# A change to a kernel

A Trainium2 kernel in raw Bass. Each change is traced through the code before it is run; then its result is given, and at the end why.

## The inputs

From the reference program:

~~~python
D_MODEL = 1024
BATCH = 1
SEQ = 512
DEPTH = 2
DEC_BATCH = 8
DEC_SEQ = 1
PAST_LEN = 2048
PAGE_SIZE = 128
EPS = 1e-6
N_SUB = 3
MACARON_W = 0.5
D_FF = 2816
HG_HEADS = 8
HG_KEY = 128
HG_VAL = 128
HG_WIDTH = HG_HEADS * HG_VAL
HG_CHUNK = 64
SSM_HEADS = 16
SSM_HEAD_DIM = 64
SSM_INNER = SSM_HEADS * SSM_HEAD_DIM
SSM_GROUPS = 4
SSM_STATE = 128
SSM_CONV = 4
SSM_CONV_CH = SSM_INNER + 2 * SSM_GROUPS * SSM_STATE
SSM_CHUNK = 64
AB_SIZES = (HG_HEADS * HG_KEY, HG_HEADS * HG_KEY, HG_WIDTH, HG_WIDTH, SSM_INNER, SSM_CONV_CH, SSM_HEADS)
AB_IN = sum(AB_SIZES)
AB_OUT = HG_WIDTH + SSM_INNER
MLA_HEADS = 16
MLA_Q_RANK = 512
MLA_KV_RANK = 256
MLA_NOPE = 128
MLA_ROPE = 64
MLA_V = 128
MLA_SCALE = (MLA_NOPE + MLA_ROPE) ** -0.5
ROPE_THETA = 10000.0
Q_BLOCK = 128
kernel_name = "hgrn2_ssd_mla_macaron_adaln_step"
F32 = jnp.float32
~~~

The reference program's inputs, by name, type and shape:

~~~text
x_prompt: float32 [1, 512, 1024]
x_sample: float32 [8, 1, 1024]
c_prompt: float32 [1, 1024]
c_sample: float32 [8, 1024]
state_hgrn: float32 [8, 8, 128, 128]
state_ssm: float32 [8, 16, 128, 64]
state_conv: float32 [8, 3, 2048]
cache_ckv: float32 [160, 128, 256]
cache_kpe: float32 [160, 128, 64]
page_table: int32 [8, 16]
ada_w: float32 [2, 1024, 9216]
ada_b: float32 [2, 9216]
norm_pre: float32 [2, 3, 1024]
norm_post: float32 [2, 3, 1024]
ffn_wg: float32 [2, 2, 1024, 2816]
ffn_wu: float32 [2, 2, 1024, 2816]
ffn_wd: float32 [2, 2, 2816, 1024]
w_in_ab: float32 [1024, 7184]
w_out_ab: float32 [2048, 1024]
hg_lb_logits: float32 [3, 1024]
hg_norm: float32 [1024]
ssm_conv_w: float32 [4, 2048]
ssm_conv_b: float32 [2048]
ssm_dt_bias: float32 [16]
ssm_a_log: float32 [16]
ssm_d: float32 [16]
ssm_norm: float32 [1024]
mla_w_dq: float32 [1024, 512]
mla_g_q: float32 [512]
mla_w_uq: float32 [512, 3072]
mla_w_dkv: float32 [1024, 320]
mla_g_kv: float32 [256]
mla_w_uk: float32 [256, 16, 128]
mla_w_uv: float32 [256, 16, 128]
mla_w_o: float32 [2048, 1024]
~~~

## The kernel

This version passes the check below. Parts that the changes do not touch are left out, as marked.

~~~python
from contextlib import ExitStack
import numpy as np
# ... lines 3 to 8 stand in the diff
AX_X = mybir.AxisListType.X
P = 128
D = 1024
DC = D // P
NP_ = 512
NB = 8
T = NP_ + NB
HT = T // 2
FC = 2816 // P
NSEQ = 1 + NB
# ... lines 19 to 21 left out
NCH = NP_ // CH
LEVELS = (64, 32, 16, 8, 4, 2, 1)
HG = 8
# ... lines 25 to 28 left out
RC = 2
ROPE = 64
# ... lines 31 to 33 left out
QR_ = 32
QUARTERS = P // QR_
PAGE_W = 4 * PAGE + 64
# ... lines 37 to 54 stand in the diff
    put("reset", np.tile((np.arange(NP_) % CH != 0), (P, 1)))
    sel = np.zeros((NB, NB, P))
    sel[np.arange(NB), np.arange(NB)] = 1
    put("sel", sel)
    sel16 = np.zeros((16, 16, P))
    sel16[np.arange(16), np.arange(16)] = 1
    put("sel16", sel16)
    put("causal", (r[:, None] <= r[None, :]).astype(np.float32))
    put("neg", np.where(r[None, :] <= r[:, None], 0.0, NEG))
    half = ROPE // 2
    inv = (10000.0 ** (-np.arange(half, dtype=np.float32) / half)).astype(np.float32)
    pos = np.concatenate([np.arange(NP_), np.full(NB, PAST)]).astype(np.float32)
    ang = (inv[:, None] * pos[None]).astype(np.float32)
    put("cos", np.tile(np.cos(ang), (4, 1)))
    put("sin", np.concatenate([-np.sin(ang), np.sin(ang)] * 2))
    perm = np.zeros((P, P))
    perm[(r // ROPE) * ROPE + (r + half) % ROPE, r] = 1
    put("perm", perm)
    put("fold", (r[:, None] % QR_ == r[None, :] % QR_).astype(np.float32))
    own = np.full((QR_, NB, NB), NEG)
    own[:, np.arange(NB), np.arange(NB)] = 0
    put("own", own)
    masks = np.zeros((P, len(LEVELS), P), np.int32)
# ... lines 78 to 84 stand in the diff
    LOADS["mod"] = 0
    n = NMOD // 3
    for layer in range(2):
        for sub in range(3):
            s = layer * 3 + sub
            if sub != 1:
                LOADS["up", s] = n
# ... lines 92 to 104 left out
            LOADS["down", s] = n
# ... lines 106 to 108 left out
def build_program(nc, A, O):
    ctx = ExitStack()
# ... lines 111 to 124 stand in the diff
        GM = sb("post_scale", [P, DC, NSEQ])
        CS = sb("silu_c", [P, DC, QR_])
        W = sb("weight_ring", [P, 2, WS * P])
        AD = sb("ada_chunks", [P, 3 * DC * P])
# ... lines 129 to 138 stand in the diff
                self.t, self.at = t, start
            def take(self, *shape, rows=P):
                n = int(np.prod(shape))
                ap = self.t[0:rows, self.at:self.at + n]
                self.at += n
                assert self.at <= self.t.shape[1], self.at
                if len(shape) == 1:
                    return ap
# ... lines 147 to 155 stand in the diff
        ar = Arena(BIG)
        OC = ar.take(16, T)
# ... lines 158 to 171 left out
        VS = ar.take(P, rows=NB)
        AT = ar.take(NCH, P)
# ... lines 174 to 180 stand in the diff
        ar = Arena(BIG, mix0)
        CW = ar.take(SG_, 4, 5)
# ... lines 183 to 209 left out
        EA = ar.take(GH, NB)
        SS = ar.take(NCH, GH, HD)
# ... lines 212 to 218 stand in the diff
        SUU = CV[:, 0:2, :]
        ar = Arena(BIG, mix0)
# ... lines 221 to 223 left out
        KPE = ar.take(T)
# ... lines 225 to 231 left out
        QR = ar.take(T)
        QP = ar.take(T)
        QN = ar.take(2, T)
# ... lines 235 to 239 left out
        SNB = ar.take(2, 4)
        SRS = ar.take(2, 4)
        SRI = ar.take(2, 4)
        ar = Arena(BIG, mla0)
# ... lines 244 to 246 left out
        PTO = ar.take(QR_, rows=NB)
        DST = ar.take(8)
        ROW = ar.take(QR_ + P, rows=1)
# ... lines 250 to 257 stand in the diff
        TABLE = sb("page_table", [1, NB * NPAGE], I32)
        stage_done = sem("stage_done")
        const_in = sem("const_in")
        wait_passed = sem("wait_passed")
        w_arrived = [sem("w_arrived0"), sem("w_arrived1")]
        w_free = sem("w_free")
        ada_arrived = sem("ada_arrived")
        mod_ready = sem("mod_ready")
        mod_sums = sem("mod_sums")
        mod_copied = sem("mod_copied")
        pre_sq = sem("pre_sq")
        sums_ready = sem("sums_ready")
        var_ready = sem("var_ready")
# ... lines 271 to 277 stand in the diff
        y_taken = sem("y_taken")
        out_stored = sem("out_stored")
        c_exp = sem("c_exp")
        N_FENCES = 32
        vec_in = sem("vec_in")
# ... lines 283 to 359 left out
        m_cks = sem("m_cks")
# ... lines 361 to 395 left out
        def fencer(eng):
            state = [0]
            def fence():
                state[0] += 1
                eng.drain().then_inc(stage_done, 1)
                eng.wait_ge(stage_done, 3 * state[0])
            return fence
        def pair(bank, cols=HT, rows=P):
            return PS[0:rows, bank:bank + 2, 0:cols]
        def two(ap):
            return ap.rearrange("p (a b) -> p a b", a=2)
        def apart(eng):
            eng.sem_inc(wait_passed, 1)
        def w_ready(pe, base, i, jj):
# ... lines 410 to 419 stand in the diff
            sp.dma_start(NPRE[:, :, :], A["norm_pre"]).then_inc(const_in, 16)
            sp.dma_start(NPOST[:, :, :], A["norm_post"]).then_inc(const_in, 16)
            sp.dma_start(TABLE[:, :], A["page_table"]).then_inc(const_in, 16)
            def load(base, i, jj, tiles, src):
                slot = (base + jj) % 2
                sp.wait_ge(w_free, i * 2 + (base + jj + 1))
                sp.dma_start(W[:, slot, 0:tiles * P], src).then_inc(w_arrived[slot], 16)
            def ffn_up(s, f):
                base = LOADS["up", s]
                with sp.Fori(0, FC // 2) as i:
                    for jj in range(2):
                        load(base, i, jj, 2 * DC, A["ffn_gu"][i * 2 + (f * FC + jj)])
            def down(s, src, tiles, first):
                base = LOADS["down", s]
                with sp.Fori(0, DC // 2) as i:
                    for jj in range(2):
                        load(base, i, jj, tiles, src[i * 2 + (first + jj)])
                        if s < 5:
                            sp.wait_ge(mod_sums, i * 2 + ((s + 1) * 8 + jj + 1))
                            sp.dma_start(AD[:, :], A["ada_w"][i * 2 + ((s + 1) * 8 + jj)]).then_inc(ada_arrived, 16)
# ... lines 440 to 442 left out
            for layer in range(2):
# ... lines 444 to 453 left out
                else:
                    base = LOADS["latent"]
# ... lines 456 to 461 left out
                    with sp.Fori(0, NB // 2) as b:
                        for bb in range(2):
                            sp.wait_ge(k_free[bb], b + 1)
                            for pg in range(NPAGE):
                                page = sp.value_load(TABLE[0:1, bass.ds(b * (2 * NPAGE) + (bb * NPAGE + pg), 1)],
                                                     min_val=0, max_val=A["pages"].shape[0] - 1)
                                sp.dma_start(PAGES[bb][pg], A["pages"][page]).then_inc(k_in[bb], 16)
# ... lines 469 to 471 left out
                ffn_up(layer * 3 + 2, layer * 2 + 1)
                down(layer * 3 + 2, A["ffn_wd"], FC, (layer * 2 + 1) * DC)
        @block.gpsimd
        def _(pool):
            pool.sem_inc(s_stored, 1)
            pool.sem_inc(st_ok, 1)
# ... lines 478 to 483 stand in the diff
                pool.dma_start(S0, A["state_hgrn"][h]).then_inc(s_loaded, 16)
                pool.wait_ge(h_s, h + 1)
# ... lines 486 to 491 left out
                pool.sem_inc(s_stored, 1)
            pool.wait_ge(stage_done, 3 * 8)
            for dst, name in ((CW, "conv_w"), (DSK, "ssm_d"), (SNW, "ssm_norm"), (DTW, "w_dt"), (SMS[:, 0:2], "ssm_small")):
                pool.dma_start(dst, A[name]).then_inc(g_in, 16)
            with pool.Fori(0, SG_) as g:
                pool.wait_ge(g_done, g + 1)
                apart(pool)
                pool.dma_start(STC, A["state_conv"][g]).then_inc(st_in, 16)
                pool.dma_start(SM0, A["state_ssm"][g]).then_inc(st_in, 16)
# ... lines 501 to 512 left out
                pool.wait_ge(st_out, g * 80 + 80)
                pool.sem_inc(st_ok, 1)
# ... lines 515 to 520 stand in the diff
            pool.wait_ge(out_stored, 32 * HG + 32)
            pool.wait_ge(stage_done, 3 * N_FENCES)
            pool.dma_start(O["y"], X[:, :, :]).then_inc(out_stored, 16)
            pool.wait_ge(out_stored, 32 * HG + 48)
        @block.tensor
        def _(pe):
            fence = fencer(pe)
            pe.sem_inc(w_free, 2)
            def product(bank, weights, moving, rows=P):
                n = len(weights)
                for k in range(n):
                    for hf in range(2):
                        last = pe.matmul(PS[0:rows, bank + hf, 0:HT], weights[k], moving[k][:, hf * HT:(hf + 1) * HT],
                                         start=(k == 0), stop=(k == n - 1))
# ... lines 535 to 540 stand in the diff
                for k in range(DC):
                    q = k % QUARTERS
                    last = pe.matmul(PS[q * QR_:(q + 1) * QR_, 4, 0:3 * P], CS[:, k, :],
                                     weights[:, k * 3 * P:(k + 1) * 3 * P], start=(k < 4), stop=(k >= 4))
                last.then_inc(mod_sums, 1)
            def mod_fold(s, i, jj):
                pe.wait_ge(mod_copied, i * 2 + (s * 8 + jj + 1))
                for c in range(3):
                    last = pe.matmul(PS[:, 5, c * NSEQ:(c + 1) * NSEQ], MS[:, c * P:(c + 1) * P],
                                     const("fold")[:, 0:NSEQ], start=True, stop=True)
                last.then_inc(mod_ready, 1)
            def modulation():
                with pe.Fori(0, NMOD // 6) as i:
                    for jj in range(2):
                        slot = w_ready(pe, LOADS["mod"], i, jj)
                        mod_sums_of(W[:, slot, :])
                        mod_fold(0, i, jj)
                fence()
            def pre_norm(s):
                pe.wait_ge(pre_sq, DC * (s + 1))
                product(0, [ONES] * DC, rows_of(Y, DC)).then_inc(sums_ready, 1)
                fence()
# ... lines 563 to 577 stand in the diff
                with pe.Fori(0, DC // 2) as i:
                    for jj in range(2):
                        slot = w_ready(pe, base, i, jj)
                        if s < 5:
                            pe.wait_ge(ada_arrived, i * 32 + (16 * (8 * s + jj + 1)))
                            mod_sums_of(AD)
                        pe.wait_ge(y_taken, i * 2 + (s * DC + jj + 1))
                        product(2 * jj, tiles(slot, 0, nk), rows_of(src, nk)).then_inc(y_ready, 1)
                        if s < 5:
                            mod_fold(s + 1, i, jj)
                fence()
            def hgrn():
                fence()
                with pe.Fori(0, HG) as h:
                    pe.wait_ge(h_done, h + 1)
                    slot = w_ready(pe, LOADS["hgrn"], h, 0)
                    product(0, tiles(slot, 0, DC), rows_of(H, DC)).then_inc(h_proj, 1)
                    product(2, tiles(slot, DC, DC), rows_of(H, DC)).then_inc(h_proj, 1)
                    slot = w_ready(pe, LOADS["hgrn"], h, 1)
                    product(4, tiles(slot, DC, DC), rows_of(H, DC)).then_inc(h_proj, 1)
# ... lines 598 to 646 left out
            def ssm():
# ... lines 648 to 656 left out
                with pe.Fori(0, SG_) as g:
                    pe.wait_ge(g_done, g + 1)
                    slot = w_ready(pe, LOADS["ssm"], g, 0)
                    for c in range(3):
                        product(2 * c, tiles(slot, c * DC, DC), rows_of(H, DC)).then_inc(g_proj, 1)
                    slot = w_ready(pe, LOADS["ssm"], g, 1)
# ... lines 663 to 718 left out
                    product(0, [ONES] * 2, rows_of(SUU, 2)).then_inc(g_ss, 1)
                fence()
            def mla():
                base = LOADS["latent"]
                for c in range(4):
                    if c % 2 == 0:
                        slot = w_ready(pe, base, 0, c // 2)
                    product(2 * c, tiles(slot, (c % 2) * DC, DC), rows_of(H, DC)).then_inc(m_proj, 1)
                slot = w_ready(pe, base, 0, 2)
                for c in range(3):
                    pe.wait_ge(m_copy, c + 2)
                    product(2 * (c + 1), tiles(slot, c * DC, DC), rows_of(H, DC)).then_inc(m_proj, 1)
                product(0, [ONES] * 4, rows_of(Y[:, 4:8, :], 4)).then_inc(m_ss, 1)
# ... lines 732 to 737 stand in the diff
                    last = pe.transpose(PS[0:NB, 4, r * P:(r + 1) * P], CKV[:, r, NP_:T], IDENT)
                last.then_inc(m_perm, 1)
                fence()
                def head_pair(i, jj):
                    n = i * 2 + jj
                    slot = w_ready(pe, LOADS["pairs"], i, jj)
                    pe.wait_ge(p_oc, n * 2 + 2)
                    for c in range(3):
                        product(2 * c, tiles(slot, 4 * ((c + 2) % 3), 4), rows_of(CQ, 4)).then_inc(p_q, 1)
                    pe.wait_ge(p_qc, n * 3 + 3)
                    product(0, [const("perm")], [QR]).then_inc(p_perm, 1)
# ... lines 749 to 791 left out
                def decode(b2, bb):
# ... lines 793 to 795 left out
                    for j in range(4):
                        for part in range(4):
                            for q in range(QUARTERS):
# ... lines 799 to 803 left out
                                else:
                                    half = part - RC
                                    pe.matmul(out[:, half * 64:half * 64 + 64], QPB[:, half, :],
                                              page[:, 4 * PAGE:4 * PAGE + 64], start=False, stop=(half == 1))
                    own = PS[0:QR_, 1, 0:NB]
# ... lines 809 to 821 left out
                    pe.matmul(PS[:, 7, 0:1], const("fold"), DST[:, 6:7], start=True, stop=True).then_inc(b_tot, 1)
# ... lines 823 to 839 left out
                for bb in range(2):
                    pe.sem_inc(k_free[bb], 1)
# ... lines 842 to 845 left out
                slot = w_ready(pe, LOADS["uv"], 0, 0)
# ... lines 847 to 852 left out
                pe.sem_inc(w_free, 1)
                slot = w_ready(pe, LOADS["uv"], 0, 1)
                for hh in range(8):
                    for k in range(RC):
                        last = pe.matmul(PS[:, 1, hh * NB:(hh + 1) * NB], W[:, slot, (k * 8 + hh) * P:(k * 8 + hh + 1) * P],
                                         OL[:, k, 8 + hh, :], start=(k == 0), stop=(k == RC - 1))
                last.then_inc(u_o, 1)
# ... lines 860 to 866 stand in the diff
                pre_norm(s)
                if s == 1:
                    hgrn()
                    ssm()
                    down(s, OC, 16)
                elif s == 4:
# ... lines 873 to 880 stand in the diff
            fence = fencer(act)
            def root(q):
                act.wait_ge(var_ready, q)
                act.activation(R[:, :], R[:, :], ACT.Sqrt).then_inc(root_ready, 1)
            def pre_norm(s):
# ... lines 886 to 905 stand in the diff
                    for jj in range(2):
                        act.wait_ge(y_ready, i * 2 + (s * DC + jj + 1))
                        act.sem_inc(w_free, 1)
                        act.activation(two(Y[:, i * 2 + jj, :]), pair(2 * jj), ACT.Copy)
                        act.activation(two(H[:, i * 2 + jj, :]), pair(2 * jj), ACT.Square).then_inc(y_taken, 1)
                fence()
            def hgrn():
# ... lines 913 to 915 left out
                with act.Fori(0, HG) as h:
                    for n, dst in enumerate((E1, E2, E3)):
                        act.wait_ge(h_proj, h * 4 + (n + 1))
                        if n == 1:
                            act.sem_inc(w_free, 1)
                        act.activation(two(dst), pair(2 * n), ACT.Exp, scale=-1.0).then_inc(h_exp, 1)
                    act.wait_ge(h_proj, h * 4 + 4)
                    act.sem_inc(w_free, 1)
                    act.activation(VV.rearrange("p a b -> p (a b)"), PS[:, 6, :], ACT.Copy)
                    act.activation(VS, PS[0:NB, 7, 0:P], ACT.Copy).then_inc(h_v, 1)
# ... lines 926 to 935 left out
                    act.activation(KDT.rearrange("p a b -> p (a b)"), PS[:, 4, :], ACT.Copy).then_inc(h_kdt, 1)
                    act.wait_ge(h_o, h * 2 + 2)
                    act.activation(SQO[:, 0:NP_], PS[:, 6, :], ACT.Square)
                    act.activation(SQO[:, NP_:T], PS[:, 7, 0:NB], ACT.Square).then_inc(h_sq, 1)
# ... lines 940 to 942 left out
                    act.activation(R[:, :], R[:, :], ACT.Exp, scale=-0.5).then_inc(h_r, 1)
                fence()
            def ssm():
# ... lines 946 to 956 left out
                with act.Fori(0, SG_) as g:
# ... lines 958 to 964 left out
                    act.activation(EV.rearrange("p a b -> p (a b)"), CV.rearrange("p a b -> p (a b)"), ACT.Exp,
                                   scale=-1.0).then_inc(g_cexp, 1)
# ... lines 967 to 994 left out
            def mla():
# ... lines 996 to 1014 left out
                with act.Fori(0, MH // 4) as i:
                    for jj in range(2):
                        n = i * 2 + jj
                        for c in range(3):
                            act.wait_ge(p_q, n * 3 + (c + 1))
                            dst = QR if c == 0 else QN[:, c - 1, :]
                            act.activation(two(dst), pair(2 * c), ACT.Copy).then_inc(p_qc, 1)
                        act.wait_ge(p_v, n + 1)
                        act.activation(VT.rearrange("p a b c -> p (a b c)").rearrange("p (a b) -> p a b", a=2),
                                       PS[:, 6:8, :], ACT.Copy).then_inc(p_vc, 1)
                        act.wait_ge(p_k, n + 1)
                        act.sem_inc(w_free, 1)
                        act.activation(KN, PS[:, 4:6, :], ACT.Copy).then_inc(p_kc, 1)
                        for hh in range(2):
                            for qb in range(4):
                                nk = (qb + 1) * P
                                act.wait_ge(p_mx, n * 8 + (hh * 4 + qb + 1))
                                act.activation(PR[:, hh, qb, 0:nk], PS[:, 4 * hh + qb, 0:nk], ACT.Exp,
                                               bias=SNB[:, hh, qb:qb + 1], scale=SCALE,
                                               accum_out=SRS[:, hh, qb:qb + 1]).then_inc(p_pr, 1)
                        for hh in range(2):
# ... lines 1036 to 1043 left out
                            act.activation(OC[:, n * 2 + hh, 0:NP_], PS[:, 4 * hh, :], ACT.Copy).then_inc(p_oc, 1)
                fence()
                with act.Fori(0, NB // 2) as b2:
                    for bb in range(2):
                        b = b2 * 2 + bb
                        act.wait_ge(b_mx, b + 1)
                        act.activation(PD.rearrange("p a b -> p (a b)"), PS[:, 0, :], ACT.Exp, bias=DST[:, 3:4],
                                       scale=SCALE, accum_out=DST[:, 4:5])
# ... lines 1052 to 1056 left out
                        act.activation(PTO, PS[0:NB, 5, 0:QR_], ACT.Copy).then_inc(b_ptc, 1)
                        act.wait_ge(b_o, b + 1)
                        act.sem_inc(k_free[bb], 1)
                fence()
                act.wait_ge(u_o, 2)
                for n in range(2):
# ... lines 1063 to 1069 stand in the diff
            for s in range(6):
                pre_norm(s)
                if s == 1:
                    hgrn()
                    ssm()
# ... lines 1075 to 1082 stand in the diff
            fence = fencer(dve)
            tt, ts, stt = dve.tensor_tensor, dve.tensor_scalar, dve.scalar_tensor_tensor
# ... lines 1085 to 1090 stand in the diff
            def bcast(ap, axis, n):
                ap = ap.unsqueeze(axis)
# ... lines 1093 to 1110 stand in the diff
                dve.wait_ge(root_ready, q)
                dve.reciprocal(R[:, :], R[:, :])
                dve.drain()
            def pre_norm(s):
                ts(AM[:, :, :], MOD[:, DC:2 * DC, :], 1.0, None, ALU.add)
                ts(GM[:, :, :], MOD[:, 2 * DC:3 * DC, :], 1.0 if s % 3 == 1 else 0.5, None, ALU.mult)
# ... lines 1117 to 1129 stand in the diff
                tt(Y[:, :, NP_:T], Y[:, :, NP_:T], GM[:, :, 1:NSEQ], ALU.mult)
                for c in range(DC):
                    stt(Y[:, c, 0:NP_], Y[:, c, 0:NP_], GM[:, c, 0:1], R[:, 0:NP_], ALU.mult, ALU.mult)
                dve.drain()
                tt(Y[:, :, NP_:T], Y[:, :, NP_:T], bcast(R[:, NP_:T], 1, DC), ALU.mult)
                for c in range(DC):
                    tt(X[:, c, 0:NP_], X[:, c, 0:NP_], Y[:, c, 0:NP_], ALU.add)
# ... lines 1137 to 1148 stand in the diff
                dve.drain()
# ... lines 1150 to 1156 stand in the diff
                dve.drain()
                tt(LB, LB, bcast(LMX, 1, 3), ALU.subtract).then_inc(lb_exp, 1)
                dve.wait_ge(lb_exp, 2)
                tt(LMX, LB[:, 0, :], LB[:, 1, :], ALU.add)
                dve.drain()
                tt(LMX, LMX, LB[:, 2, :], ALU.add)
# ... lines 1163 to 1169 left out
                with dve.Fori(0, HG) as h:
# ... lines 1171 to 1180 left out
                    ts(FG, E2R, HP[:, 1:2], HP[:, 0:1], ALU.mult, ALU.add).then_inc(h_f, 1)
# ... lines 1182 to 1188 left out
                    dve.tensor_tensor_scan(BB, const("reset"), EB, 0.0, ALU.mult, ALU.add)
                    dve.drain().then_inc(h_d, 1)
                    B4 = BB.rearrange("p (a b) -> p a b", b=CH)
                    tt(KD.rearrange("p (a b) -> p a b", b=CH), B4[:, :, CH - 1:CH].to_broadcast([P, NCH, CH]), B4,
                       ALU.subtract).then_inc(h_d, 1)
                    for n, m in enumerate(LEVELS):
# ... lines 1195 to 1198 left out
                        tt(d[:, :, 0, :], ref, b[:, :, 0, :], ALU.subtract).then_inc(h_d, 1)
# ... lines 1200 to 1218 left out
                    ident = bcast(IDENT, 1, NCH)
                    for n in range(1 + len(LEVELS)):
                        dve.wait_ge(h_p, h * 8 + (n + 1))
                        src = PS[:, n % 4, :].rearrange("p (a b) -> p a b", a=NCH)
# ... lines 1223 to 1248 left out
            def ssm():
# ... lines 1250 to 1265 left out
                dve.tensor_tensor_scan(LA[:, 0:NP_], const("reset", 16), DTV[:, 0:NP_], 0.0, ALU.mult, ALU.add)
# ... lines 1267 to 1270 left out
                with dve.Fori(0, SG_) as g:
# ... lines 1272 to 1277 left out
                    dve.tensor_copy(SELG.rearrange("p a b -> p (a b)"), const("sel16", 16)[:, bass.ds(g * (GH * P), GH * P)])
# ... lines 1279 to 1356 left out
                    ts(two(R[:, :]), pair(0), 1.0 / (2 * P), EPS, ALU.mult, ALU.add).then_inc(g_var, 1)
# ... lines 1358 to 1363 left out
            def mla():
                dve.wait_ge(m_ss, 1)
                ts(two(R[:, :]), pair(0), 1.0 / (4 * P), EPS, ALU.mult, ALU.add).then_inc(m_var, 1)
# ... lines 1367 to 1373 stand in the diff
                dve.wait_ge(m_ss, 2)
                ts(two(R[:, :]), pair(0), 1.0 / (RC * P), EPS, ALU.mult, ALU.add).then_inc(m_var, 1)
                dve.wait_ge(m_root, 2)
                dve.reciprocal(R[:, :], R[:, :])
# ... lines 1378 to 1418 left out
                with dve.Fori(0, NB) as b:
# ... lines 1420 to 1433 left out
                    ts(ROW[:, QR_:QR_ + P].rearrange("p (a b) -> p a b", a=QUARTERS),
                       bcast(ROW[:, 0:QR_], 1, QUARTERS), -SCALE, None, ALU.mult).then_inc(b_m, 1)
# ... lines 1436 to 1438 left out
                    tt(DST[:, 6:7], DST[:, 4:5], DST[:, 5:6], ALU.add).then_inc(b_sum, 1)
# ... lines 1440 to 1449 left out
            def rotate(dst):
                bank = 2 if dst is KPE else 0
                tt(two(TMP), pair(bank), two(const("sin")), ALU.mult)
# ... lines 1453 to 1459 stand in the diff
            tt(CS[:, :, 0:NSEQ], CR, CE, ALU.mult).then_inc(c_exp, 1)
            modulation(0)
            for s in range(6):
                pre_norm(s)
                if s == 1:
                    hgrn()
                    ssm()
# ... lines 1467 to 1477 stand in the diff
def _lay_out(v):
# ... lines 1479 to 1485 stand in the diff
    out["ada_w"] = v["ada_w"].reshape(2, DC, P, 24, 3 * P).transpose(0, 3, 2, 1, 4).reshape(48, P, 3 * DC * P)
    out["ada_b"] = v["ada_b"].reshape(6, NMOD, P).transpose(2, 0, 1)
    out["norm_pre"] = v["norm_pre"].reshape(6, DC, P).transpose(2, 0, 1)
    out["norm_post"] = v["norm_post"].reshape(6, DC, P).transpose(2, 0, 1)
    g, u = (v[n].reshape(4, DC, P, FC, P).transpose(0, 3, 2, 1, 4).reshape(4 * FC, P, DC * P)
# ... lines 1491 to 1494 left out
    q, f, i, gate = (_tiled(w[:, n * 1024:(n + 1) * 1024], DC, HG) for n in range(4))
# ... lines 1496 to 1545 left out
def kernel(**inputs):
# ... lines 1547 to 1551 left out
    A = {n: nc.dram_tensor(f"in_{n}", a.shape, _mybir.dt.from_np(a.dtype), kind="ExternalInput").ap()
# ... lines 1553 to 1560 left out
    def rows(a):
# ... lines 1562 to 1571 left out
~~~

## The check

Each version is built for the chip and then run in the instruction-level simulator with its race detector on. The run must end, and the outputs must be finite and agree with the reference within bounds. A version can fail by a data race, a semaphore race, a deadlock, NaN or inf, wrong values, a read of memory that it has not written, or a refusal by the build. The simulator fills memory that was never written with NaN and refuses most reads of bytes that still belong to an earlier tile.

## Change 1, to the kernel above

~~~diff
--- before.py
+++ after.py
@@ -3,6 +3,8 @@
 import concourse.bass as bass
 from concourse import mybir
 F32 = mybir.dt.float32
+F32R = mybir.dt.float32r
+BF16 = mybir.dt.bfloat16
 I32 = mybir.dt.int32
 ALU = mybir.AluOpType
 ACT = mybir.ActivationFunctionType
@@ -37,18 +39,21 @@
 SCALE = float((128 + 64) ** -0.5)
 NEG = -1e30
 _COLS = {}
-_at = 0
-for _name, _n in (("ident", P), ("ones", P), ("reset", NP_), ("sel", NB * P), ("sel16", 16 * P), ("causal", P),
-                  ("neg", P), ("cos", T), ("sin", T), ("perm", P), ("own", NB * NB),
-                  ("fold", P)):
-    _COLS[_name] = (_at, _at + _n)
-    _at += _n
-N_CONST = _at
+_WIDTH = []
+for _table, _entries in enumerate((
+        (("ident", P), ("ones", P), ("fold", P)),
+        (("reset", NP_), ("sel", NB * P), ("sel16", 16 * P), ("causal", P), ("neg", P), ("cos", T), ("sin", T),
+         ("perm", P), ("own", NB * NB)))):
+    _at = 0
+    for _name, _n in _entries:
+        _COLS[_name] = (_table, _at, _at + _n)
+        _at += _n
+    _WIDTH.append(_at)
 def constants():
-    t = np.zeros((P, N_CONST), np.float32)
+    tables = [np.zeros((P, n), np.float32) for n in _WIDTH]
     def put(name, a):
-        a0, a1 = _COLS[name]
-        t[:a.shape[0], a0:a1] = a.reshape(a.shape[0], a1 - a0)
+        t, a0, a1 = _COLS[name]
+        tables[t][:a.shape[0], a0:a1] = a.reshape(a.shape[0], a1 - a0)
     r = np.arange(P)
     put("ident", np.eye(P))
     put("ones", np.ones((P, P)))
@@ -78,7 +83,7 @@
     s, u = r[:, None], r[None, :]
     for n, m in enumerate(LEVELS):
         masks[:, n] = (s // (2 * m) == u // (2 * m)) & ((s // m) % 2 == 0) & ((u // m) % 2 == 1)
-    return t, masks
+    return tables[0], tables[1], masks
 WS = 24
 LOADS = {}
 def _plan():
@@ -111,14 +116,20 @@
     with ctx:
         def sb(name, shape, dt=F32):
             return ctx.enter_context(nc.sbuf_tensor(name, shape, dt))
+        def shared(name, width, *layouts):
+            seen = []
+            for layout in layouts:
+                with ExitStack() as inner:
+                    seen.append([inner.enter_context(nc.sbuf_tensor(n, shape, dt)) for n, shape, dt in layout])
+            return [sb(name, [P, width])] + seen
         def sem(name):
             return ctx.enter_context(nc.semaphore(name))
         PS = ctx.enter_context(nc.psum_tensor("PS", [P, 8, 512], F32))
-        CT = sb("consts", [P, N_CONST])
-        MSK = sb("level_masks", [P, len(LEVELS), P], I32)
+        CT = sb("consts", [P, _WIDTH[0]])
         X = sb("residual", [P, DC, T])
-        H = sb("hidden", [P, DC, T])
-        Y = sb("sub_out", [P, DC, T])
+        H, (HB, HL) = shared("hidden", DC * T, [("hid_bf", [P, DC, T], BF16), ("hid_rest", [P, DC, T], BF16)])
+        Y, (HH,) = shared("sub_out", DC * T, [("hid_hi", [P, DC, T], F32R)])
+        H, Y = (t[:, :].rearrange("p (a b) -> p a b", a=DC) for t in (H, Y))
         R = sb("inv_rms", [P, T])
         MOD = sb("modulation", [P, NMOD, NSEQ])
         AM = sb("pre_scale", [P, DC, NSEQ])
@@ -129,10 +140,18 @@
         ADB = sb("ada_bias", [P, 6, NMOD])
         NPRE = sb("norm_pre", [P, 6, DC])
         NPOST = sb("norm_post", [P, 6, DC])
-        BIG = sb("arena", [P, 23600])
+        PARTS, (WH, WB, WL_, SILU), (CT2, MSK) = shared(
+            "weight_parts", _WIDTH[1] + len(LEVELS) * P,
+            [("w_hi", [P, 2, DC * P], F32R), ("w_bf", [P, 2, DC * P], BF16), ("w_rest", [P, 2, DC * P], BF16),
+             ("gate", [P, 2, T], F32)],
+            [("mixer_consts", [P, _WIDTH[1]], F32), ("level_masks", [P, len(LEVELS), P], I32)])
+        BIG, (GH_, GB, GL, MST) = shared(
+            "arena", 23600,
+            [("gu_hi", [P, FC, T], F32R), ("gu_bf", [P, FC, T], BF16), ("gu_rest", [P, FC, T], BF16),
+             ("mod_space", [P, 3 * P + 2 * DC * NSEQ], F32)])
         def const(name, rows=P):
-            a0, a1 = _COLS[name]
-            return CT[0:rows, a0:a1]
+            table, a0, a1 = _COLS[name]
+            return (CT, CT2)[table][0:rows, a0:a1]
         IDENT, ONES = const("ident"), const("ones")
         class Arena:
             def __init__(self, t, start=0):
@@ -147,9 +166,8 @@
                 names = "abcd"[:len(shape)]
                 return ap.rearrange(f"p ({' '.join(names)}) -> p {' '.join(names)}",
                                     **{k: v for k, v in zip(names, shape)})
-        ar = Arena(BIG)
-        GU = ar.take(FC, T)
-        SILU = ar.take(2, T)
+        NORMED = Arena(BIG).take(DC, T)
+        ar = Arena(MST)
         MS = ar.take(3 * P)
         CR = ar.take(DC, NSEQ)
         CE = ar.take(DC, NSEQ)
@@ -174,7 +192,7 @@
         ST = ar.take(NCH, P)
         SQO = ar.take(T)
         RH = ar.take(T)
-        yar = Arena(Y[:].rearrange("p a b -> p (a b)"))
+        yar = Arena(Y.rearrange("p a b -> p (a b)"))
         DL = yar.take(len(LEVELS), NP_)
         S0 = ar.take(NB, P)
         VK = ar.take(NB, P)
@@ -212,7 +230,7 @@
         ssm_e = ar.at
         EV = ar.take(4, T)
         SEG = EV[:, :, 0:NP_]
-        yar = Arena(Y[:].rearrange("p a b -> p (a b)"))
+        yar = Arena(Y.rearrange("p a b -> p (a b)"))
         SM0 = yar.take(NB, GH, HD)
         CEX = yar.take(GH, NP_)
         YV = GZ
@@ -250,8 +268,8 @@
         PD = ar.take(4, PAGE)
         PDO = ar.take(NB, rows=QR_)
         OP = ar.take(RC * P)
-        har = Arena(H[:].rearrange("p a b -> p (a b)"))
-        yar = Arena(Y[:].rearrange("p a b -> p (a b)"))
+        har = Arena(H.rearrange("p a b -> p (a b)"))
+        yar = Arena(Y.rearrange("p a b -> p (a b)"))
         PAGES = [[ar.take(PAGE_W) for _ in range(NPAGE)],
                  [har.take(PAGE_W) for _ in range(7)] + [yar.take(PAGE_W) for _ in range(7)]
                  + [ar.take(PAGE_W) for _ in range(2)]]
@@ -271,7 +289,9 @@
         root_ready = sem("root_ready")
         xr_ready = sem("xr_ready")
         hid_ready = sem("hid_ready")
-        gu_ready = sem("gu_ready")
+        w_hi_ready = sem("w_hi_ready")
+        w_rest_ready = sem("w_rest_ready")
+        part_done = sem("part_done")
         silu_ready = sem("silu_ready")
         gu_taken = sem("gu_taken")
         y_ready = sem("y_ready")
@@ -410,10 +430,26 @@
             slot = (base + jj) % 2
             pe.wait_ge(w_arrived[slot], i * 16 + 16 * ((base + jj) // 2 + 1))
             return slot
+        UP_G, DOWN_G = 2, -(-FC // DC)
+        FFN_G = FC * UP_G + DC * DOWN_G
+        def group(f, down, i, jj, j):
+            per = DOWN_G if down else UP_G
+            fixed = f * FFN_G + (FC * UP_G if down else 0) + jj * per + j
+            return i * (2 * per) + fixed if not isinstance(i, int) else 2 * per * i + fixed, fixed % 2
+        def tiles_in(down, j):
+            return min(DC, FC - j * DC) if down else DC
+        def staggered(eng, loads, cut, finish):
+            cut(0, 0)
+            with eng.Fori(0, loads // 2 - 1) as i:
+                for jj in range(2):
+                    cut(i, jj + 1)
+                    finish(i, jj)
+            cut(loads // 2 - 1, 1)
+            for jj in range(2):
+                finish(loads // 2 - 1, jj)
         @block.sync
         def _(sp):
             sp.dma_start(CT[:, :], A["const"]).then_inc(const_in, 16)
-            sp.dma_start(MSK[:, :, :], A["masks"]).then_inc(const_in, 16)
             sp.dma_start(X[:, :, :], A["x"]).then_inc(const_in, 16)
             sp.dma_start(CR, A["c"]).then_inc(const_in, 16)
             sp.dma_start(ADB[:, :, :], A["ada_b"]).then_inc(const_in, 16)
@@ -478,6 +514,8 @@
             pool.wait_ge(stage_done, 3 * 5)
             pool.dma_start(LB, A["lb_logits"]).then_inc(vec_in, 16)
             pool.dma_start(HVEC[:, 2, :], A["hg_norm"]).then_inc(vec_in, 16)
+            pool.dma_start(CT2[:, :], A["mixer_const"]).then_inc(vec_in, 16)
+            pool.dma_start(MSK[:, :, :], A["masks"]).then_inc(vec_in, 16)
             with pool.Fori(0, HG) as h:
                 pool.wait_ge(h_done, h + 1)
                 apart(pool)
@@ -515,6 +553,7 @@
             pool.wait_ge(stage_done, 3 * 21)
             pool.dma_start(GQ, A["mla_gq"]).then_inc(m_cks, 16)
             pool.dma_start(GKV, A["mla_gkv"]).then_inc(m_cks, 16)
+            pool.dma_start(CT2[:, :], A["mixer_const"]).then_inc(m_cks, 16)
             pool.wait_ge(m_norm, 3)
             pool.dma_start(O["ckv"], CKV).then_inc(out_stored, 16)
             pool.dma_start(O["kpe"], KPE[0:ROPE, :]).then_inc(out_stored, 16)
@@ -535,6 +574,17 @@
                 return last
             def tiles(slot, first, n):
                 return [W[:, slot, (first + k) * P:(first + k + 1) * P] for k in range(n)]
+            def product_of_parts(bank, buf, n, first, hi, bf, rest, start, stop):
+                for k in range(n):
+                    cols = slice(k * P, (k + 1) * P)
+                    for hf in range(2):
+                        out = PS[:, bank + hf, 0:HT]
+                        half = slice(hf * HT, (hf + 1) * HT)
+                        pe.matmul(out, WH[:, buf, cols], hi[:, first + k, half], start=start and k == 0, stop=False)
+                        pe.matmul(out, WB[:, buf, cols], rest[:, first + k, half], start=False, stop=False)
+                        last = pe.matmul(out, WL_[:, buf, cols], bf[:, first + k, half], start=False,
+                                         stop=stop and k == n - 1)
+                return last
             def rows_of(buf, n):
                 return [buf[:, k, :] for k in range(n)]
             def mod_sums_of(weights):
@@ -563,15 +613,30 @@
             def post_norm(s):
                 product(0, [ONES] * DC, rows_of(H, DC)).then_inc(sums_ready, 1)
                 fence()
-            def ffn_up(s, n):
-                base = LOADS["up", s]
+            def ffn_up(f):
                 with pe.Fori(0, FC // 2) as i:
                     for jj in range(2):
-                        slot = w_ready(pe, base, i, jj)
-                        pe.wait_ge(gu_taken, i * 2 + (n * FC + jj + 1))
-                        product(4 * jj, tiles(slot, 0, DC), rows_of(H, DC))
-                        last = product(4 * jj + 2, tiles(slot, DC, DC), rows_of(H, DC))
-                        last.then_inc(gu_ready, 1)
+                        pe.wait_ge(gu_taken, i * 2 + (f * FC + jj + 1))
+                        for j in range(UP_G):
+                            g, buf = group(f, False, i, jj, j)
+                            pe.wait_ge(w_rest_ready, g + 1)
+                            product_of_parts(4 * jj + 2 * j, buf, DC, 0, HH, HB, HL, True, True)\
+                                .then_inc(part_done, 1)
+                fence()
+            def ffn_down(s, f):
+                with pe.Fori(0, DC // 2) as i:
+                    for jj in range(2):
+                        if s < 5:
+                            pe.wait_ge(ada_arrived, i * 32 + (16 * (8 * s + jj + 1)))
+                            mod_sums_of(AD)
+                        pe.wait_ge(y_taken, i * 2 + (s * DC + jj + 1))
+                        for j in range(DOWN_G):
+                            g, buf = group(f, True, i, jj, j)
+                            pe.wait_ge(w_rest_ready, g + 1)
+                            product_of_parts(2 * jj, buf, tiles_in(True, j), j * DC, GH_, GB, GL, j == 0,
+                                             j == DOWN_G - 1).then_inc(part_done, 1)
+                        if s < 5:
+                            mod_fold(s + 1, i, jj)
                 fence()
             def down(s, src, nk):
                 base = LOADS["down", s]
@@ -732,6 +797,7 @@
                 pe.wait_ge(m_copy, 7)
                 pe.wait_ge(m_var, 1)
                 product(0, [ONES] * 2, rows_of(QN, 2)).then_inc(m_ss, 1)
+                pe.wait_ge(m_cks, 48)
                 product(2, [const("perm")], [QR]).then_inc(m_perm, 1)
                 pe.wait_ge(m_norm, 2)
                 for r in range(RC):
@@ -860,7 +926,7 @@
                 pe.wait_ge(u_o, 2)
                 pe.sem_inc(w_free, 1)
                 fence()
-            pe.wait_ge(const_in, 128)
+            pe.wait_ge(const_in, 112)
             pe.wait_ge(c_exp, 2)
             modulation()
             for s in range(6):
@@ -873,8 +939,9 @@
                     mla()
                     down(s, OC, 16)
                 else:
-                    ffn_up(s, (0, None, 1, 2, None, 3)[s])
-                    down(s, GU, FC)
+                    f = (0, None, 1, 2, None, 3)[s]
+                    ffn_up(f)
+                    ffn_down(s, f)
                 post_norm(s)
         @block.scalar
         def _(act):
@@ -886,20 +953,38 @@
                 for c in range(DC):
                     act.activation(Y[:, c, :], X[:, c, :], ACT.Square).then_inc(pre_sq, 1)
                 root(2 * s + 1)
+                dst = H if s % 3 == 1 else NORMED
                 for c in range(DC):
                     act.wait_ge(xr_ready, s * DC + c + 1)
-                    act.activation(H[:, c, 0:NP_], H[:, c, 0:NP_], ACT.Identity, bias=MOD[:, c, 0:1],
-                                   scale=AM[:, c, 0:1])
+                    act.activation(dst[:, c, 0:NP_], dst[:, c, 0:NP_], ACT.Identity, bias=MOD[:, c, 0:1],
+                                   scale=AM[:, c, 0:1]).then_inc(hid_ready, 1)
                 fence()
             def post_norm(s):
                 root(2 * s + 2)
                 fence()
-            def ffn_up(n):
-                with act.Fori(0, FC // 2) as i:
-                    for jj in range(2):
-                        act.wait_ge(gu_ready, i * 2 + (n * FC + jj + 1))
-                        act.sem_inc(w_free, 1)
-                        act.activation(two(SILU[:, jj, :]), pair(4 * jj), ACT.Silu).then_inc(silu_ready, 1)
+            def ffn_cut(f, down, base):
+                def cut(i, jj):
+                    slot = w_ready(act, base, i, jj)
+                    for j in range(DOWN_G if down else UP_G):
+                        g, buf = group(f, down, i, jj, j)
+                        n = tiles_in(down, j) * P
+                        src = W[:, slot, j * DC * P:j * DC * P + n]
+                        act.wait_ge(part_done, g + 1)
+                        act.activation(WB[:, buf, 0:n], src, ACT.Copy)
+                        act.activation(WH[:, buf, 0:n], src, ACT.Copy).then_inc(w_hi_ready, 1)
+                return cut
+            def ffn_up(s, f):
+                def finish(i, jj):
+                    act.wait_ge(part_done, group(f, False, i, jj, UP_G - 1)[0] + 3)
+                    act.activation(two(SILU[:, jj, :]), pair(4 * jj), ACT.Silu).then_inc(silu_ready, 1)
+                staggered(act, FC, ffn_cut(f, False, LOADS["up", s]), finish)
+                fence()
+            def ffn_down(s, f):
+                def finish(i, jj):
+                    act.wait_ge(part_done, group(f, True, i, jj, DOWN_G - 1)[0] + 3)
+                    act.activation(two(Y[:, i * 2 + jj, :]), pair(2 * jj), ACT.Copy)
+                    act.activation(two(H[:, i * 2 + jj, :]), pair(2 * jj), ACT.Square).then_inc(y_taken, 1)
+                staggered(act, DC, ffn_cut(f, True, LOADS["down", s]), finish)
                 fence()
             def down(s):
                 with act.Fori(0, DC // 2) as i:
@@ -1063,7 +1148,7 @@
                     act.activation(OC[:, 8 * n:8 * n + 8, NP_:T],
                                    PS[:, n, 0:8 * NB].rearrange("p (a b) -> p a b", a=8), ACT.Copy)
                 fence()
-            act.wait_ge(const_in, 128)
+            act.wait_ge(const_in, 112)
             act.activation(CE.rearrange("p a b -> p (a b)"), CR.rearrange("p a b -> p (a b)"),
                            ACT.Exp, scale=-1.0).then_inc(c_exp, 1)
             fence()
@@ -1075,8 +1160,11 @@
                 elif s == 4:
                     mla()
                 else:
-                    ffn_up((0, None, 1, 2, None, 3)[s])
-                down(s)
+                    f = (0, None, 1, 2, None, 3)[s]
+                    ffn_up(s, f)
+                    ffn_down(s, f)
+                if s % 3 == 1:
+                    down(s)
                 post_norm(s)
         @block.vector
         def _(dve):
@@ -1085,6 +1173,7 @@
             dve.sem_inc(mod_sums, 1)
             dve.sem_inc(gu_taken, 2)
             dve.sem_inc(y_taken, 2)
+            dve.sem_inc(part_done, 2)
             dve.sem_inc(p_oc, 2)
             dve.sem_inc(h_done, 1)
             dve.sem_inc(h_ptk, 4)
@@ -1093,18 +1182,31 @@
                 shape = list(ap.shape)
                 shape[axis] = n
                 return ap.to_broadcast(shape)
+            def mod_step(s, i, jj):
+                dve.wait_ge(mod_sums, i * 2 + (s * 8 + jj + 2))
+                if s == 0:
+                    dve.sem_inc(w_free, 1)
+                dve.tensor_copy(MS, PS[:, 4, 0:3 * P]).then_inc(mod_copied, 1)
+                dve.wait_ge(mod_ready, i * 2 + (s * 8 + jj + 1))
+                start = i * 6 + 3 * jj
+                tt(MOD[:, bass.ds(start, 3), :], PS[:, 5, 0:3 * NSEQ].rearrange("p (a b) -> p a b", a=3),
+                   bcast(ADB[:, s, bass.ds(start, 3)], 2, NSEQ), ALU.add)
             def modulation(s):
                 with dve.Fori(0, NMOD // 6) as i:
                     for jj in range(2):
-                        dve.wait_ge(mod_sums, i * 2 + (s * 8 + jj + 2))
-                        if s == 0:
-                            dve.sem_inc(w_free, 1)
-                        dve.tensor_copy(MS, PS[:, 4, 0:3 * P]).then_inc(mod_copied, 1)
-                        dve.wait_ge(mod_ready, i * 2 + (s * 8 + jj + 1))
-                        tt(MOD[:, bass.ds(i * 6 + 3 * jj, 3), :],
-                           PS[:, 5, 0:3 * NSEQ].rearrange("p (a b) -> p a b", a=3),
-                           bcast(ADB[:, s, bass.ds(i * 6 + 3 * jj, 3)], 2, NSEQ), ALU.add)
-                fence()
+                        mod_step(s, i, jj)
+                fence()
+            def ffn_cut(f, down, base):
+                def cut(i, jj):
+                    slot = (base + jj) % 2
+                    for j in range(DOWN_G if down else UP_G):
+                        g, buf = group(f, down, i, jj, j)
+                        n = tiles_in(down, j) * P
+                        dve.wait_ge(w_hi_ready, g + 1)
+                        tt(WL_[:, buf, 0:n], W[:, slot, j * DC * P:j * DC * P + n], WH[:, buf, 0:n].bitcast(F32),
+                           ALU.subtract).then_inc(w_rest_ready, 1)
+                    dve.drain().then_inc(w_free, 1)
+                return cut
             def inv_rms(q, width):
                 dve.wait_ge(sums_ready, q)
                 ts(two(R[:, :]), pair(0), 1.0 / width, EPS, ALU.mult, ALU.add).then_inc(var_ready, 1)
@@ -1117,13 +1219,22 @@
                 dve.drain()
                 tt(AM[:, :, :], AM[:, :, :], bcast(NPRE[:, s, :], 2, NSEQ), ALU.mult)
                 tt(GM[:, :, :], GM[:, :, :], bcast(NPOST[:, s, :], 2, NSEQ), ALU.mult)
+                dst = H if s % 3 == 1 else NORMED
                 inv_rms(2 * s + 1, D)
                 for c in range(DC):
-                    tt(H[:, c, :], X[:, c, :], R[:, :], ALU.mult).then_inc(xr_ready, 1)
-                dve.drain()
-                tt(H[:, :, NP_:T], H[:, :, NP_:T], AM[:, :, 1:NSEQ], ALU.mult)
-                dve.drain()
-                tt(H[:, :, NP_:T], H[:, :, NP_:T], MOD[:, 0:DC, 1:NSEQ], ALU.add)
+                    tt(dst[:, c, :], X[:, c, :], R[:, :], ALU.mult).then_inc(xr_ready, 1)
+                dve.drain()
+                tt(dst[:, :, NP_:T], dst[:, :, NP_:T], AM[:, :, 1:NSEQ], ALU.mult)
+                dve.drain()
+                tt(dst[:, :, NP_:T], dst[:, :, NP_:T], MOD[:, 0:DC, 1:NSEQ], ALU.add)
+                if s % 3 != 1:
+                    dve.drain()
+                    for c in range(DC):
+                        dve.wait_ge(hid_ready, s * DC + c + 1)
+                        dve.tensor_copy(HH[:, c, :], NORMED[:, c, :])
+                        dve.tensor_copy(HB[:, c, :], NORMED[:, c, :])
+                    dve.drain()
+                    tt(HL[:, :, :], NORMED, HH[:, :, :].bitcast(F32), ALU.subtract)
                 fence()
             def post_norm(s):
                 inv_rms(2 * s + 2, D)
@@ -1137,12 +1248,24 @@
                 dve.drain()
                 tt(X[:, :, NP_:T], X[:, :, NP_:T], Y[:, :, NP_:T], ALU.add)
                 fence()
-            def ffn_up(n):
-                with dve.Fori(0, FC // 2) as i:
-                    for jj in range(2):
-                        dve.wait_ge(silu_ready, i * 2 + (n * FC + jj + 1))
-                        tt(two(GU[:, i * 2 + jj, :]), pair(4 * jj + 2), two(SILU[:, jj, :]),
-                           ALU.mult).then_inc(gu_taken, 1)
+            def ffn_up(s, f):
+                def finish(i, jj):
+                    n = i * 2 + jj
+                    dve.wait_ge(silu_ready, n + (f * FC + 1))
+                    gu = SILU[:, jj, :]
+                    tt(two(gu), pair(4 * jj + 2), two(gu), ALU.mult).then_inc(gu_taken, 1)
+                    dve.drain()
+                    dve.tensor_copy(GB[:, n, :], gu)
+                    dve.tensor_copy(GH_[:, n, :], gu)
+                    dve.drain()
+                    tt(GL[:, n, :], gu, GH_[:, n, :].bitcast(F32), ALU.subtract)
+                staggered(dve, FC, ffn_cut(f, False, LOADS["up", s]), finish)
+                fence()
+            def ffn_down(s, f):
+                def finish(i, jj):
+                    if s < 5:
+                        mod_step(s + 1, i, jj)
+                staggered(dve, DC, ffn_cut(f, True, LOADS["down", s]), finish)
                 fence()
             def sigmoid(e):
                 ts(e, e, 1.0, None, ALU.add)
@@ -1150,7 +1273,7 @@
                 dve.reciprocal(e, e)
                 dve.drain()
             def hgrn():
-                dve.wait_ge(vec_in, 32)
+                dve.wait_ge(vec_in, 64)
                 tt(LMX, LB[:, 0, :], LB[:, 1, :], ALU.max)
                 dve.drain()
                 tt(LMX, LMX, LB[:, 2, :], ALU.max)
@@ -1367,7 +1490,7 @@
                 dve.wait_ge(m_root, 1)
                 dve.reciprocal(R[:, :], R[:, :])
                 dve.drain()
-                dve.wait_ge(m_cks, 32)
+                dve.wait_ge(m_cks, 48)
                 for c in range(4):
                     stt(CQ[:, c, :], CQ[:, c, :], GQ[:, c:c + 1], R[:, :], ALU.mult, ALU.mult)
                 dve.drain().then_inc(m_norm, 1)
@@ -1453,7 +1576,7 @@
                 tt(dst, QR, const("cos"), ALU.mult)
                 dve.drain()
                 return tt(dst, dst, TMP, ALU.add)
-            dve.wait_ge(const_in, 128)
+            dve.wait_ge(const_in, 112)
             dve.wait_ge(c_exp, 1)
             dve.memset(CS[:, :, :], 0.0)
             sigmoid(CE)
@@ -1467,11 +1590,11 @@
                 elif s == 4:
                     mla()
                 else:
-                    ffn_up((0, None, 1, 2, None, 3)[s])
-                if s < 5:
+                    f = (0, None, 1, 2, None, 3)[s]
+                    ffn_up(s, f)
+                    ffn_down(s, f)
+                if s % 3 == 1:
                     modulation(s + 1)
-                else:
-                    fence()
                 post_norm(s)
 def _tiled(w, k, n):
     return w.reshape(k, P, n, P).transpose(2, 1, 0, 3)
@@ -1479,7 +1602,7 @@
     cat = np.concatenate
     c = np.ascontiguousarray
     out = {}
-    out["const"], out["masks"] = constants()
+    out["const"], out["mixer_const"], out["masks"] = constants()
     x = cat([v["x_prompt"][0], v["x_sample"][:, 0]])
     out["x"] = x.T.reshape(DC, P, T).transpose(1, 0, 2)
     out["c"] = cat([v["c_prompt"], v["c_sample"]]).T.reshape(DC, P, NSEQ).transpose(1, 0, 2)
~~~

### Trace

1. The hunks, in order.
- Header: adds `F32R`, `BF16`. `_COLS` is split into two tables: ident/ones/fold stay in `CT`, the rest go to `CT2`.
- Allocation: `shared` gives overlapping views. `HB`/`HL` lie over `H`, `HH` over `Y`. `WH`/`WB`/`WL_`/`SILU` overlap `CT2`/`MSK` in `weight_parts`. `GH_`/`GB`/`GL`/`MST` lie over `BIG`, and `NORMED` is at the start of `BIG`.
- Semaphores: `gu_ready` goes; `w_hi_ready`, `w_rest_ready`, `part_done` come.
- Helpers: `group`, `tiles_in`, `staggered`.
- Sync and gpsimd: the mask load leaves `const_in`; `CT2`/`MSK` are loaded under `vec_in`, and `CT2` again under `m_cks`.
- Tensor: `product_of_parts`, a new `ffn_up`, a new `ffn_down`, a wait on `m_cks`, `const_in` at 112.
- Scalar: `pre_norm` into `NORMED`, `ffn_cut`, staggered `ffn_up`/`ffn_down`.
- Vector: `part_done` preset to 2, `mod_step`, `ffn_cut`, part splitting in `pre_norm`, staggered `ffn_up`/`ffn_down`.
- Host: three constant outputs.

2. Space. `_WIDTH[1]` = 512+1024+2048+128+128+520+520+128+64 = 5072 words, plus 896 for masks = 5968. The weight layout takes 2048+1024+1024+1040 = 5136, which fits. In `BIG`: 11440+5720+5720+528 = 23408 of 23600. `HB`+`HL` = 4160 words, equal to `H`. `CT` shrinks by 5072 words and the separate 896-word mask disappears, so the total does not grow.

3. Constant loads. Seven loads remain on `const_in` (CT, X, CR, ADB, NPRE, NPOST, TABLE): 7 × 16 = 112, as waited. `vec_in` has LB, HVEC, CT2, MSK = 64, as waited. `m_cks` has GQ, GKV, CT2 = 48, and both vector and tensor wait for 48 before `cos`/`sin`/`perm`. Can a `CT2` load overwrite weight parts still in use? The first is behind `stage_done` 3*5, which is modulation plus pre, up, down and post of s = 0. The first load is closed by that wait. Some `mla` fences are in left-out lines, so 3*21 cannot be counted forward. Counted back from `N_FENCES = 32` with four in `mla`, it is the end of s = 3.

4. `pre_norm` for s = 0. `NORMED` is written by vector, scaled by scalar with `.then_inc(hid_ready, 1)`, then split after `dve.wait_ge(hid_ready, s * DC + c + 1)`. Does `HH` overwrite squares in `Y` that the sums still need? Vector passed `sums_ready` in `inv_rms`, after the tensor product over `Y`. `HL` reads `HH` after a drain. This closes at the fence before `ffn_up`.

5. Operands. `HH`, `WH`, `GH_` are written as F32R by copies, then matmul pairs are F32R×F32R and BF16×BF16, 260 columns into one bank. The subtractions take SBUF operands starting at partition 0. Nothing here is in the wrong memory.

6. `group` numbers. `DOWN_G` = 3, `FFN_G` = 22*2+8*3 = 68. Up of f = 0 uses g = 0..43, down uses 44..67, and parity picks the buffer. `staggered` with 22 loads: cut 0, ten trips cutting 1..20 and finishing 0..19, then cut 21 and finish 20, 21. With 8 loads: cut 0, three trips cutting 1..6 and finishing 0..5, then cut 7, finish 6, 7. Counts are complete.

7. `ffn_up` hand-offs. `part_done` starts at 2, so group g done means value g+3. Scalar's `act.wait_ge(part_done, g + 1)` therefore asks for group g-2. Load 1 has groups 2 and 3, needing 0 and 1, both of load 0. A middle load 10 needs groups 18 and 19, of load 9; the last, 21, needs 40 and 41, of load 20. Tensor's load n also waits `gu_taken` n+1, preset 2, so it needs load n-2 finished, and vector finishes n-2 before cutting n. No cycle.

8. Is `SILU[jj]` overwritten while vector still splits it, since `gu_taken` fires before the splits? Scalar writes it for load n after `part_done` of load n, which needs `w_rest_ready` from vector's cut n. That cut follows finish n-2 on the vector engine's strict FIFO, per the Trainium skill's TensorE page. The splits precede the incrementing subtraction. Closed.

9. `w_free` and W. Vector's `dve.drain().then_inc(w_free, 1)` follows its wait on `w_hi_ready`, so both scalar copies of the slot are behind it too. One release per load. Closed.

10. `ffn_down` for s = 0, f = 0, tensor's program per load: `mod_sums_of(AD)`, the `y_taken` wait, three groups, then `mod_fold(s + 1, i, jj)`, which begins with `pe.wait_ge(mod_copied, i * 2 + (s * 8 + jj + 1))`. For load 0 that is 1*8+0+1 = 9. Initial `modulation(0)` made 4*2 = 8 increments. The ninth is in `mod_step(1, 0, 0)`, called only by vector's `finish(0, 0)`.

11. Where does vector call it? `staggered` runs `cut(0, 0)`, then `cut(i, jj + 1)` before `finish(i, jj)`. So `cut(0, 1)` must end before `mod_step(1, 0, 0)` begins. Load 0 has groups 44, 45, 46; load 1 has 47, 48, 49.
- `cut(0, 0)`: scalar's group 46 needs `part_done` 47, which is group 44 done. Tensor does groups 44..46 without waiting for `mod_copied`. Passes.
- `cut(0, 1)`: group 47 needs 48 (group 45), group 48 needs 49 (group 46). Both pass.
- Group 49: scalar waits `part_done` >= 50, which is group 47 done. Vector waits `w_hi_ready` >= 50 for scalar's group 49.

12. Can tensor do group 47? It belongs to load 1 and follows `mod_fold(1, 0, 0)` in tensor's order. That waits for `mod_copied` 9, from vector, which sits in `cut(0, 1)` waiting for scalar's group 49, which waits for group 47. The cycle is tensor → vector → scalar → tensor.

13. Can something else break the cycle? `part_done` gets its preset 2 and one per group, so after groups 44..46 it stands at 49. The printed vector presets do not include `mod_copied`. The AD supply does not matter: tensor is already past AD 0. In `ffn_up` two groups per load with two buffers never reach into the same load; three groups do. No slow or fast schedule changes this.

14. The remaining places. `down` for s = 1 and 4 keeps plain `modulation(s + 1)` on vector, with no cut ahead of it. s = 5 has no `mod_fold`, so its down phase would be free of the cycle. `MS` lies beyond the `GL` words, so it does not clobber the gate products.

15. Weighing. The allocation, constant reloads, splitting and `ffn_up` hand-offs close on the printed lines. The cycle in the first `ffn_down`, at load 1, is met on every schedule before any output is written. A hang is forecast: tensor at `mod_copied` 9, scalar at `part_done` 50, vector at `w_hi_ready` 50.

Verdict before the run: it deadlocks (chance of passing: 3 in 100).

### Result

The version deadlocked.

~~~text
DeadlockException: Deadlock detected!
simulate(): machine quiescent with 20 timeline(s) still parked — deadlock:
  Core 0: PE waits for DVE, DVE waits for ACT, ACT waits for PE.
  The program has branches, so an instruction said to be still to come may never run.
  Core 0: PE is stuck at I-1780 (Matmult, kernel.py:599): mod_copied (Sem109) is 8 and must be >= 9. DVE I-6803 (TensorCopy, kernel.py:1189) would add 1, but comes 3 instructions after I-6796, where DVE is stuck; 15 more instructions would add to it.
  Core 0: DVE is stuck at I-6796 (TensorTensor, kernel.py:1206): w_hi_ready (Sem116) is 49 and must be >= 50. ACT I-5314 (Activation, kernel.py:974) adds 1 on each pass of its loop, and ACT is stuck in that loop at I-5323; 68 more instructions would add to it.
  Core 0: ACT is stuck at I-5323 (Activation, kern
~~~

## Trying a fix

Steps 10 to 12 found this: PE at `mod_copied` 8 of 9 is `mod_fold(1, 0, 0)`, DVE at `w_hi_ready` 49 of 50 is group 49. ACT's line is cut. The repair must run vector's `mod_step` for a load before the next load's `cut`.

~~~diff
--- before.py
+++ after.py
@@ -1263,8 +1263,10 @@
                 fence()
             def ffn_down(s, f):
-                def finish(i, jj):
-                    if s < 5:
-                        mod_step(s + 1, i, jj)
-                staggered(dve, DC, ffn_cut(f, True, LOADS["down", s]), finish)
+                cut = ffn_cut(f, True, LOADS["down", s])
+                with dve.Fori(0, DC // 2) as i:
+                    for jj in range(2):
+                        cut(i, jj)
+                        if s < 5:
+                            mod_step(s + 1, i, jj)
                 fence()
             def sigmoid(e):
~~~

Vector now runs `cut(n)` and then `mod_step(n)`, so tensor's fold of load n needs nothing from load n+1. Scalar finishes load n-2 before cutting n, so `y_taken` closes too. Counts, presets and fences stay. The hang hid everything after it: part products, reloads of `CT2`, and gate products reaching further into `BIG`, where left-out store waits may matter. Those make a second fault possible, but a pass is likelier. Chance of passing: 64 in 100.

The patched version deadlocked.

~~~text
DeadlockException: Deadlock detected!
simulate(): machine quiescent with 6 timeline(s) still parked — deadlock:
  Core 0: SP waits for ACT, ACT waits for PE, PE waits for SP.
  The program has branches, so an instruction said to be still to come may never run.
  Core 0: SP is stuck at I-8715 (FusedRegOps, just before kernel.py:462): w_free (Sem105) is 64 and must be >= 65. ACT I-5613 (EventSemaphore, just before kernel.py:994) would add 1, but ACT is stuck at it; 28 more instructions would add to it.
  Core 0: ACT is stuck at I-5613 (EventSemaphore, just before kernel.py:994): y_ready (Sem121) is 2 and must be >= 9. PE I-2530 (Matmult, kernel.py:572) adds 1 on each pass of its loop, and PE is stuck in that loop at I-8876; 3 more instructions would add to it.
[cut]
~~~

### A second try, on top of the first

The first cycle is gone; the one it hid now shows, so the first cause was right. In `down(1)`, ACT needs `y_ready` >= 1*8+0+0+1 = 9, but the value is 2, and SP lacks ACT's release: `w_free` is 64 of 65. Change 1 moved the feed-forward down phases to `part_done`, so `y_ready` no longer gets their eight increments per sublayer. PE gave two in `down(1)`, for loads 0 and 1; load 2 needs the weight SP withholds. ACT's wait still counts s*DC. A repair must count only s = 1 and 4: `s // 3` gives offsets 0 and 8. Incrementing in `ffn_down` would add a signal that nothing there consumes. `y_taken` is still incremented in every sublayer, so its s*DC holds; `hid_ready` and `xr_ready` likewise.

~~~diff
--- before.py
+++ after.py
@@ -990,5 +990,5 @@
                 with act.Fori(0, DC // 2) as i:
                     for jj in range(2):
-                        act.wait_ge(y_ready, i * 2 + (s * DC + jj + 1))
+                        act.wait_ge(y_ready, i * 2 + (s // 3 * DC + jj + 1))
                         act.sem_inc(w_free, 1)
                         act.activation(two(Y[:, i * 2 + jj, :]), pair(2 * jj), ACT.Copy)
~~~

For s = 1 the waits run 1 to 8, for s = 4 they run 9 to 16, matching the sixteen increments that tensor makes. Each load's release then reaches SP. An uncounted increment follows the counted ones on tensor's queue, so no semaphore race is expected. The run has now passed the first feed-forward sublayer, hgrn and ssm; unproved are `mla` with its `CT2` reload, the larger reach into `BIG`, and accuracy. Chance of passing: 73 in 100.

The patched version passed the check.

The check now passes; no chip was used. The first try's run tested the first patch alone, and it removed the first cycle. The second patch cures its fault by the count. The first also cures, but over-orders: "must run vector's `mod_step` for a load before the next load's `cut`" is too strong. On vector's queue only the `mod_copied` increment has to precede the cut of the next load's third group, and tensor could instead fold after the next load's first group, ahead of its `mod_sums_of(AD)`. For `s < 5`, Vector's cutting ahead in `ffn_down` is given up. "must count only s = 1 and 4" is too strong too: one `y_ready` increment per load in `ffn_down` would also meet the old count.

## Why change 1 failed

A wait in a cycle of in-order engine programs never ends; a wait for a count beyond all increments that can still come never ends either. Both rules come from the code and the messages. Before the change, vector ran `modulation(s + 1)` without cuts, and plain `down` made `y_ready` increments in every sublayer. A chip would hang too: the Trainium skill's page on debugging hangs names unsatisfiable semaphore waits as a cause.

The trace in hindsight. The forecast was right, and steps 10 to 12 decided it. Step 3 gives a false reason: a forward count to the 21st fence passes through `hgrn` and `ssm`, parts of which are left out, while the fences of `mla` come after it and matter only to the backward count. That backward count took four `mla` fences, some in left-out lines, so step 15 overstates when it says that the constant reloads close on the printed lines.

One fault was missed: step 14 looked at `down` for s = 1 and 4 but passed over scalar's count of `y_ready` there. The first try's run showed it as a second deadlock. Tensor's load 2 lacked `y_taken` as well: it needs 11 there and the value stands at 10, because scalar gives the next one only after its `y_ready` wait.

The failing run stopped before the later phases. The patched version's run reached the end, which agrees with the trace where it found no fault in lines that this version shares, among them the constant reloads and the `ffn_up` hand-offs.

To carry over. When a loop is software-pipelined so that an engine prepares the next load first, compare groups per load with the buffers, and check whether the consumer needs that engine's end-of-load work before it frees one. When a loop stops incrementing a semaphore, recount the waits of the loops that still use it.
